# Two layers mixing attention, gated delta recurrence and pooling, then feed-forward

A Trainium2 kernel in raw Bass, and a series of changes to it. Each change is traced through the code, then its result is given.

The kernel runs `DEPTH` = 2 layers as one hardware loop on each of five queues: `sync` moves data, `gpsimd` and `scalar` split operands into low and high parts, `vector` does elementwise work and `tensor` multiplies. Weight units pass through a ring of `RING` = 3 slots in `stg`, `wh` and `wl`, counted by `w_loaded`, `w_hi`, `w_lo` and `unit_done`. Each layer normalizes `h`, projects it, mixes it by attention, recurrence and pooling, adds the result, and then runs a feed-forward part. PSUM is used as four pairs of banks tracked by `pair_free` and `job_done`, while `h` is stored to `h_dram` and reloaded twice a layer. All ordering between engines comes from semaphores, whose targets inside the layer loop are computed from `layer` and the step index.

## The inputs

The reference program's inputs, by name, type and shape:

~~~text
x: float32 [1, 1024, 1024]
pre_mix_norm: float32 [2, 1024]
post_mix_norm: float32 [2, 1024]
pre_ffn_norm: float32 [2, 1024]
post_ffn_norm: float32 [2, 1024]
w_in: float32 [2, 1024, 2064]
pool_w: float32 [2, 4, 64, 64]
pool_scale: float32 [2, 256]
q_norm: float32 [2, 64]
k_norm: float32 [2, 64]
gdn_conv: float32 [2, 5, 768]
gdn_a_log: float32 [2, 2, 4]
gdn_dt_bias: float32 [2, 2, 4]
gdn_norm: float32 [2, 64]
w_out: float32 [2, 1024, 1024]
w_up: float32 [2, 1024, 5632]
ffn_conv: float32 [2, 3, 5632]
w_down: float32 [2, 2816, 1024]
~~~

## The kernel

This version passes the check below. Parts that the changes do not touch are left out, as marked.

~~~python
from contextlib import ExitStack
import numpy as np
import concourse.bass as bass
from concourse import mybir
F32 = mybir.dt.float32
F32R = mybir.dt.float32r
ACT = mybir.ActivationFunctionType
ALU = mybir.AluOpType
AX = mybir.AxisListType
P = 128
DEPTH, T, D = 2, 1024, 1024
KT = D // P
HALF = T // 2
EPS = 1e-6
HD = 64
NQT = 4
NCH = 16
CH = 64
NDP = 4
FT = 22
PARTS = FT // 2
POOL_T, Q_T, K_T, V_T, GK_T, GQ_T, GV_T, Z_T = 0, 2, 6, 7, 8, 10, 12, 14
IN_ORDER = [GK_T, GK_T + 1, GQ_T, GQ_T + 1, GV_T, GV_T + 1, "gates", Z_T, Z_T + 1, K_T, V_T,
            Q_T, Q_T + 1, Q_T + 2, Q_T + 3, POOL_T, POOL_T + 1]
Y_TILES = [POOL_T, POOL_T + 1, Q_T, Q_T + 1, Q_T + 2, Q_T + 3, Z_T, Z_T + 1]
MIX_T = 8
N_IN, N_OUT = len(IN_ORDER), KT
N_FFN = 2 * FT + FT
N_S2 = N_OUT + N_FFN
N_UNITS = N_IN + N_S2
RING = 3
IN_USES = [len(range(s, N_IN, RING)) for s in range(RING)]
SLOT_USES = [IN_USES[s] + len(range(s, N_S2, RING)) for s in range(RING)]
V_NORM, V_PSCALE, V_QN, V_KN, V_GCONV, V_GN, V_FCONV = 0, 32, 34, 35, 36, 66, 67
V_ALOG, V_DT = V_FCONV + 3 * 2 * FT, V_FCONV + 3 * 2 * FT + 1
NV = V_DT + 1
def _plan():
    uses, jobs, at = [0] * 4, [0] * 4, {}
    def add(name, pair, job, times=1):
        at[name] = (pair, uses[pair], jobs[pair])
        uses[pair] += times
        jobs[pair] += times if job else 0
# ... lines 43 to 46 left out
    def job(name):
        add(name, 2 + flip[0], True)
        flip[0] ^= 1
# ... lines 50 to 70 left out
MIX_JOBS = {
# ... lines 72 to 81 left out
USE, PAIR_USES, PAIR_JOBS = _plan()
HN_TILES = [GK_T, GK_T + 1, GQ_T, GQ_T + 1, K_T, Q_T, Q_T + 1, Q_T + 2, Q_T + 3]
CONST_COLS = 9 * P + 24
H_POOL = [1, 3, 5]
H_VECTOR = [k for k in range(KT) if k not in H_POOL]
PADW = 16
OWED_SLOT = (N_OUT + 3) % RING
def build(nc, x_in, weights, vecs, pool_w, consts, tables, edges_in, out, h_dram, n_dram, t_dram, b_dram):
    with ExitStack() as ctx:
        KB = 1024
        base = 1152
        R1, R2, R3, RW = base, base + 64 * KB, base + 128 * KB, base + 160 * KB
        RC = RW + 36 * KB
        cursor = [RC]
        def at(name, shape, dt, off):
            return nc.alloc_sbuf_tensor_at(name, shape, dt, offset=off)
        def small(name, shape, dt=F32):
            n = int(np.prod(shape[1:])) * 4
            off = cursor[0]
            cursor[0] += (n + 31) // 32 * 32
            return at(name, shape, dt, off)
# ... lines 103 to 161 left out
        TMP = 600
        tmp = small("solve_tmp", [P, TMP])
        assert cursor[0] <= 229368, cursor[0]
        ps = nc.alloc_psum_tensor("ps", [P, 8, HALF], F32)
        def sem(name):
            return ctx.enter_context(nc.semaphore(name))
# ... lines 168 to 249 left out
        def unit(stream, u, it=0, stride=0):
            s = u % RING
            return s, (IN_USES[s] if stream else 0) + u // RING + it * (stride // RING)
        def pair_before(layer, name, extra=0):
            q, n, _ = USE[name]
            return pair_free[q], layer * PAIR_USES[q] + n + extra
        def job_at(layer, name, extra=0):
            q, _, n = USE[name]
            return job_done[q], layer * PAIR_JOBS[q] + n + extra + 1
        def pair_after(layer, name):
            return pair_before(layer, name, 1)
        def banks(name):
            q = USE[name][0]
            return ps[:, 2 * q:2 * q + 2, :].rearrange("p a t -> p (a t)")
        def bank(q, half):
            return ps[:, 2 * q + half, :]
        def halves(half):
            return slice(half * HALF, (half + 1) * HALF)
        def h_tile(subs, k):
            if k in H_POOL:
                return h_pool, len(H_POOL) * subs + H_POOL.index(k) + 1
            return h_tiles, len(H_VECTOR) * subs + H_VECTOR.index(k) + 1
        def cols(c, n=1):
            return slice(c * CH, (c + n) * CH)
        def flat(ap):
            return ap.rearrange("p a f -> p (a f)")
        def bank_pair(q):
            return ps[:, 2 * q:2 * q + 2, :].rearrange("p a t -> p (a t)")
        def ffn_tap(f, which, tap):
            return vec[:, bass.ds(V_FCONV + 3 * which * FT + 3 * f + tap, 1)]
        def down_jobs(layer, q, parts):
            return layer * PAIR_JOBS[q] + USE[("down", q - 2)][2] + 4 * parts
        def inst(dp, t):
            return dp * NCH + (t if dp < 2 else NCH - 1 - t)
        block = ctx.enter_context(nc.Block())
        @block.sync
        def _(sp):
# ... lines 287 to 290 left out
            def load(layer, stream, u, it=0, stride=0):
                s, n = unit(stream, u, it, stride)
                if stream:
                    sp.wait_ge(w_lo[s], (layer + 1) * SLOT_USES[s] + (n - SLOT_USES[s]))
                else:
                    sp.wait_ge(w_lo[s], layer * SLOT_USES[s] + n)
                row = layer * N_UNITS + (N_IN if stream else 0) + u + it * stride
                sp.dma_start(stg[:, s, :], weights[bass.ds(row, 1)].rearrange("a p n -> (a p) n"))\
                  .then_inc(w_loaded[s], 16)
            with sp.Fori(0, DEPTH) as layer:
                for u in range(RING):
                    load(layer, 0, u)
                sp.wait_ge(h_tiles, 10 * layer + 5)
                sp.dma_start(vec[:], vecs[bass.ds(layer, 1)].rearrange("a p n -> (a p) n")).then_inc(vec_in, 16)
                sp.dma_start(pw[:].rearrange("p a n -> p (a n)"), pool_w[bass.ds(layer, 1)].rearrange("a p n -> (a p) n")).then_inc(vec_in, 16)
                sp.wait_ge(sq_added, 32 * layer + 8)
                sp.dma_start(h_dram, h[:]).then_inc(h_out, 16)
                sp.wait_ge(x_lo_odd, 12 * layer + 4)
                sp.wait_ge(x_lo_even, 12 * layer + 4)
                sp.dma_start(proj[:, 0:2, :], tables).then_inc(tab_in, 16)
                with sp.Fori(0, 4) as it:
                    for j in range(RING):
                        load(layer, 0, 3 + j, it, RING)
                for u in range(15, N_IN):
                    load(layer, 0, u)
# ... lines 316 to 331 left out
                sp.wait_ge(t_out, 32 * (layer + 1))
                for d in range(2):
                    for e in range(2):
                        sp.dma_start(tt[64 * e:64 * e + 64, 32 * d:32 * d + 32, :],
                                     t_dram[d * 64 + e * 32:d * 64 + e * 32 + 32].rearrange("i p f -> p i f"))\
                          .then_inc(t_back, 16)
                sp.wait_ge(y_ready, 8 * (layer + 1))
                for u in range(RING):
                    load(layer, 1, u)
                sp.wait_ge(h_out, 32 * layer + 16)
                sp.wait_ge(ygdn, 2 * layer + 2)
                sp.dma_start(h[:], h_dram).then_inc(h_back, 16)
                for u in range(RING, 13):
                    load(layer, 1, u)
                sp.wait_ge(sq_added, 32 * layer + 24)
                sp.dma_start(h_dram, h[:]).then_inc(h_out, 16)
                load(layer, 1, 13)
                with sp.Fori(0, (N_S2 - 14) // RING) as it:
                    for j in range(RING):
                        load(layer, 1, 14 + j, it, RING)
                sp.wait_ge(h_out, 32 * layer + 32)
                sp.wait_ge(hid_lo, FT * layer + FT)
                sp.wait_ge(hid_hi, FT * layer + FT)
                sp.dma_start(h[:], h_dram).then_inc(h_back, 16)
            for k in range(KT):
                sp.wait_ge(*h_tile(2 * DEPTH, k))
                sp.dma_start(out[:, k, :], h[:, k, :]).then_inc(out_done, 16)
            sp.wait_ge(out_done, 16 * KT)
        @block.gpsimd
        def _(pool):
            def split_lo(layer, stream, u, it=0, stride=0):
                s, n = unit(stream, u, it, stride)
                pool.wait_ge(w_hi[s], layer * SLOT_USES[s] + n + 1)
                pool.tensor_tensor(wl[:, s, :], stg[:, s, :], wh[:, s, :].bitcast(F32), ALU.subtract)\
                    .then_inc(w_lo[s], 1)
            def x_lo_tiles(layer, n, src):
                for k in range(1, KT, 2):
                    pool.wait_ge(x_hi, 24 * layer + 8 * n + k + 1)
                    pool.tensor_tensor(xs[:, 1, k, :], src(k), xs[:, 0, k, :].bitcast(F32), ALU.subtract)\
                        .then_inc(x_lo_odd, 1)
            def add_mixed(layer, sub):
                for n, k in enumerate(H_POOL):
                    pool.wait_ge(mixed, 3 * (2 * layer + sub) + n + 1)
                    pool.tensor_tensor(h[:, k, :], h[:, k, :], proj[:, MIX_T + k, :], ALU.add).then_inc(h_pool, 1)
            with pool.Fori(0, DEPTH) as layer:
                for u in range(2):
                    split_lo(layer, 0, u)
                x_lo_tiles(layer, 0, lambda k: nxf[:, k % 4, :])
                split_lo(layer, 0, 2)
                with pool.Fori(0, 4) as it:
                    for j in range(RING):
                        split_lo(layer, 0, 3 + j, it, RING)
                split_lo(layer, 0, 15)
                pool.wait_ge(n_back, 16 * (layer + 1))
                pool.wait_ge(beta_ready, layer + 1)
                pool.tensor_tensor(sys_[:], sys_[:], beta_n[:].unsqueeze(1).to_broadcast([P, CH, CH]), ALU.mult)
                for j in range(1, CH - 1):
# ... lines 389 to 409 left out
                A, B = pad[:, 0, :], pad[:, 1, :]
                for gi in range(2):
# ... lines 412 to 427 left out
                    for r, S in ((slice(0, 64), B), (slice(64, P), A)):
                        S = S[r, c:c + T]
# ... lines 430 to 438 left out
                pool.drain()
                pool.wait_ge(y_ready, 8 * (layer + 1))
                pool.wait_ge(sc_exp, layer + 1)
                for pr in range(2):
# ... lines 443 to 445 left out
                                       proj[:, GK_T + dp % 2, :].rearrange("p (c f) -> p c f", f=CH),
                                       skg[:, dp, :].unsqueeze(2).to_broadcast([P, NCH, CH]), ALU.mult)\
                        .then_inc(kg_ready, 1)
                for u in range(2):
                    split_lo(layer, 1, u)
                x_lo_tiles(layer, 1, lambda k: proj[:, Y_TILES[k], :])
                for u in range(2, 10):
                    split_lo(layer, 1, u)
                add_mixed(layer, 0)
                x_lo_tiles(layer, 2, lambda k: nxf[:, k % 4, :])
                split_lo(layer, 1, 10)
                with pool.Fori(0, (N_S2 - 11) // RING) as it:
                    for j in range(RING):
                        split_lo(layer, 1, 11 + j, it, RING)
                add_mixed(layer, 1)
        @block.scalar
        def _(act):
            def split_hi(layer, stream, u, it=0, stride=0):
                s, n = unit(stream, u, it, stride)
                act.wait_ge(w_loaded[s], 16 * (layer * SLOT_USES[s] + n + 1))
                act.wait_ge(unit_done[s], layer * SLOT_USES[s] + n)
                act.activation(wh[:, s, :], stg[:, s, :], ACT.Copy).then_inc(w_hi[s], 1)
            def wait_unit(layer, stream, u, it=0, stride=0):
                s, n = unit(stream, u, it, stride)
                act.wait_ge(unit_done[s], layer * SLOT_USES[s] + n + 1)
            def square(layer, norm, k, src):
                act.wait_ge(sq_added, 32 * layer + 8 * norm + (k - 1 if norm or k >= 2 else 0))
                sq = late_work if norm == 3 else proj
                act.activation(sq[:, k % 2, :], src, ACT.Square).then_inc(sq_ready, 1)
            def squares_of_h(layer, sub):
                for k in range(KT):
                    act.wait_ge(*h_tile(2 * layer + sub, k))
                    square(layer, 2 * sub, k, h[:, k, :])
            def rsqrt_row(layer, name, row=nrs):
                s, v = job_at(layer, name)
                act.wait_ge(s, v)
                act.activation(row, banks(name), ACT.Ln, scale=1.0 / D, bias=eps1[:, 0:1])\
                    .then_inc(pair_free[USE[name][0]], 1)
                act.drain()
                act.activation(row, row, ACT.Exp, scale=-0.5).then_inc(rs_ready, 1)
            def x_hi_norm(layer, sub):
                for k in range(KT):
                    act.wait_ge(xf_ready, 16 * layer + 8 * sub + k + 1)
                    act.activation(xs[:, 0, k, :], nxf[:, k % 4, :], ACT.Copy).then_inc(x_hi, 1)
            act.wait_ge(consts_in, 32)
            act.wait_ge(consts_made, 2)
            act.preload_act_table_set("natural_log_exp_and_others")
            with act.Fori(0, DEPTH) as layer:
                for u in range(2):
                    split_hi(layer, 0, u)
                squares_of_h(layer, 0)
                rsqrt_row(layer, "norm0")
                x_hi_norm(layer, 0)
                act.wait_ge(vec_in, 32 * (layer + 1))
                with act.Fori(0, 2) as it:
                    for j in range(RING):
                        split_hi(layer, 0, j + 2, it, RING)
                        wait_unit(layer, 0, j, it, RING)
# ... lines 504 to 524 left out
                def hn_square(j):
                    act.drain()
                    if j >= 3:
                        act.wait_ge(hn_done, 9 * layer + j - 2)
                    act.activation(wk[:, j % 3, :], proj[:, HN_TILES[j], :], ACT.Square).then_inc(hsq_ready, 1)
                def hn_rsqrt(j):
                    s, v = job_at(layer, ("hn", j))
# ... lines 532 to 538 left out
                def token_major(name, t):
                    s, v = job_at(layer, name)
                    act.wait_ge(s, v)
                    act.activation(proj[:, t, :], banks(name), ACT.Copy).then_inc(pair_free[USE[name][0]], 1)
                def q_hi_split(i, e, part):
                    r = slice(64 * e, 64 * e + 64)
                    out = qa[64 * part:64 * part + 64, e, :]
                    ins = act.activation(out, proj[r, bass.ds(Q_T + i, 1), :].rearrange("p a t -> p (a t)"), ACT.Copy)
                    if part == 1:
                        ins.then_inc(q_hi, 1)
                def copy_unit(u):
                    if u + 2 < N_IN:
                        split_hi(layer, 0, u + 2)
                    wait_unit(layer, 0, u)
                    act.activation(proj[:, IN_ORDER[u], :], banks(("in", u)), ACT.Copy).then_inc(pair_free[u % 2], 1)
                hn_square(0)
                copy_unit(7)
# ... lines 556 to 600 left out
                copy_unit(16)
                act.activation(ka[0:64, 0, :], proj[0:64, K_T, :], ACT.Copy).then_inc(kv_hi, 1)
                act.activation(ka[64:P, 1, :], proj[64:P, K_T, :], ACT.Copy).then_inc(kv_hi, 1)
                act.activation(ka[0:64, 1, :], proj[64:P, K_T, :], ACT.Copy)
                act.wait_ge(va_ones, layer + 1)
# ... lines 606 to 608 left out
                act.activation(va[:, :, 0, 0:HD], vt[:, :, 0, :], ACT.Copy)
                act.activation(va[:, :, 1, HD:P], vt[:, :, 1, :], ACT.Copy).then_inc(pair_free[USE["vt"][0]], 1)
                for part in range(2):
                    q_hi_split(0, 1, part)
# ... lines 613 to 617 left out
                def probabilities(n, kt):
                    act.wait_ge(score_ready, 8 * n + kt + 1)
                    act.wait_ge(pv_done, 8 * n + kt - 1 if kt else 8 * n)
                    act.activation(prob[:, kt % 2, :], bank_pair(1 + kt % 2), ACT.Exp, scale=HD ** -0.5)\
                       .then_inc(prob_ready, 1)
                def first_of_next(n):
                    act.wait_ge(score_ready, 8 * n + 9)
                    act.wait_ge(pv_done, 8 * n + 7)
                    act.activation(prob[:, 0, :], bank_pair(1), ACT.Exp, scale=HD ** -0.5).then_inc(prob_ready, 1)
                def head(i, e, ahead):
                    n = 8 * layer + 2 * i + e
                    for kt in range(2, 8):
                        probabilities(n, kt)
                    if ahead >= 1:
                        first_of_next(n)
                    if ahead >= 2:
                        for part in range(2):
                            q_hi_split(i + 1, e, part)
                    if ahead >= 1:
                        probabilities(n + 1, 1)
                    r, o = slice(64 * e, 64 * e + 64), slice(64 - 64 * e, 128 - 64 * e)
                    act.wait_ge(o_copied, n + 1)
                    act.activation(rinv[r, :], ocp[o, :], ACT.Ln)
                    act.drain()
                    act.activation(rinv[r, :], rinv[r, :], ACT.Exp, scale=-1.0).then_inc(rinv_ready, 1)
# ... lines 643 to 654 left out
                       .then_inc(pair_free[USE[("pool", g)][0]], 1)
                for dp in range(NDP):
                    s, v = job_at(layer, ("u", dp))
                    act.wait_ge(s, v)
                    act.activation(u_all[:, :, dp, :], banks(("u", dp)).rearrange("p (c f) -> p c f", f=CH), ACT.Copy)\
                       .then_inc(pair_free[USE[("u", dp)][0]], 1)
                for g in range(2):
                    act.activation(proj[:, Z_T + g, :], proj[:, Z_T + g, :], ACT.Silu)
                act.preload_act_table_set("natural_log_exp_and_others")
                for u in range(2):
                    split_hi(layer, 1, u)
                for t in range(NCH):
                    act.wait_ge(ot_ready, NCH * layer + t + 1)
                    for d, c in ((0, t), (1, NCH - 1 - t)):
                        ins = act.activation(of[:, 2 * d:2 * d + 2, c, :],
                                             ps[:, 2 + 2 * (t % 2):4 + 2 * (t % 2), cols(d)],
                                             ACT.Copy)
                    ins.then_inc(ot_out, 1)
                act.wait_ge(y_ready, 8 * (layer + 1))
                def y_hi(k):
                    if k >= 6:
                        act.wait_ge(ygdn, 2 * layer + k - 5)
                    act.activation(xs[:, 0, k, :], proj[:, Y_TILES[k], :], ACT.Copy).then_inc(x_hi, 1)
                def output_rsqrt(g):
                    s, v = job_at(layer, ("gn", g))
                    act.wait_ge(s, v)
                    r = of[:, 2 + g, :, :].rearrange("p c f -> p (c f)")
                    act.activation(r, banks(("gn", g)), ACT.Ln, scale=1.0 / HD, bias=eps1[:, 0:1])\
                       .then_inc(pair_free[USE[("gn", g)][0]], 1)
                    act.drain()
                    act.activation(r, r, ACT.Exp, scale=-0.5).then_inc(ors, 1)
                y_hi(0)
                for g in range(2):
                    act.wait_ge(osum, 2 * layer + g + 1)
                    act.activation(opnd[:, g, :], of[:, g, :, :].rearrange("p c f -> p (c f)"), ACT.Square)\
                       .then_inc(osq_ready, 1)
                for k in (1, 2):
                    y_hi(k)
                output_rsqrt(0)
                y_hi(3)
                output_rsqrt(1)
                for k in range(4, KT):
                    y_hi(k)
                for u in range(N_OUT):
                    split_hi(layer, 1, u + 2)
                    wait_unit(layer, 1, u)
                    if u == 0:
                        act.wait_ge(x_lo_even, 12 * layer + 8)
                        act.wait_ge(x_lo_odd, 12 * layer + 8)
                    act.wait_ge(sq_added, 32 * layer + 8 + u - 1)
                    act.activation(nsq[:, u % 2, :], banks(("out", u)), ACT.Square).then_inc(sq_ready, 1)
                    act.activation(proj[:, MIX_T + u, :], banks(("out", u)), ACT.Copy).then_inc(pair_free[u % 2], 1)
                rsqrt_row(layer, "comb0")
                squares_of_h(layer, 1)
# ... lines 709 to 711 left out
                def up_part(p, par, u, it, stride):
                    for b in range(2):
# ... lines 714 to 717 left out
                        wait_unit(layer, 1, g, it, stride)
                        act.wait_ge(prod_done, nf - 1 if stride else FT * layer)
                        act.activation(cg[:, b, :], bank_pair(0), ACT.Copy, scale=ffn_tap(f, 0, 1)).then_inc(gate_centre, 1)
                        act.wait_ge(*pair_before(layer, "gate", f + 1))
                        act.activation(cg[:, b, :], cg[:, b, :], ACT.Gelu_apprx_tanh).then_inc(gelu_done, 1)
                        split_hi(layer, 1, v + 2, it, stride)
                        wait_unit(layer, 1, v, it, stride)
                        act.activation(cv[:, b, :], bank_pair(1), ACT.Copy, scale=ffn_tap(f, 1, 1)).then_inc(val_centre, 1)
                        act.wait_ge(prod_done, nf + 1)
                        act.wait_ge(job_done[3], down_jobs(layer, 3, p - 1 if stride else 0))
                        act.activation(hid[:, 2 * par + b, 0, :], pr_[:, b, :], ACT.Copy).then_inc(hid_hi, 1)
                up_part(0, 0, N_OUT, 0, 0)
                with act.Fori(0, (PARTS - 1) // 2) as it:
# ... lines 731 to 741 left out
        def _(dve):
            def wait_unit(layer, stream, u, it=0, stride=0):
                s, n = unit(stream, u, it, stride)
                dve.wait_ge(unit_done[s], layer * SLOT_USES[s] + n + 1)
            def free(name):
                return pair_free[USE[name][0]]
            def wait_job(layer, name):
                dve.wait_ge(*job_at(layer, name))
            def norm_col(norm, k):
                return vec[:, V_NORM + 8 * norm + k:V_NORM + 8 * norm + k + 1]
            def add_square(layer, norm, work, k):
                sq, acc = work[:, 0:2, :], work[:, 2, :]
                if k == 0:
                    return
                dve.drain()
                dve.wait_ge(sq_ready, 32 * layer + 8 * norm + k + 1)
                if k == 1:
                    dve.tensor_tensor(acc, sq[:, 0, :], sq[:, 1, :], ALU.add).then_inc(sq_added, 2)
                else:
                    dve.tensor_tensor(acc, acc, sq[:, k % 2, :], ALU.add).then_inc(sq_added, 1)
            def x_lo_tile(layer, n, k, src):
                dve.wait_ge(x_hi, 24 * layer + 8 * n + k + 1)
                dve.tensor_tensor(xs[:, 1, k, :], src, xs[:, 0, k, :].bitcast(F32), ALU.subtract)\
                   .then_inc(x_lo_even, 1)
            def norm_x(layer, sub):
                dve.wait_ge(rs_ready, 4 * layer + 2 * sub + 1)
                for k in range(KT):
                    if k >= 4:
                        dve.wait_ge(x_hi, 24 * layer + 16 * sub + k - 3)
                        if k % 2 == 1:
                            dve.wait_ge(x_lo_odd, 12 * layer + 8 * sub + (k - 3) // 2)
                    if k in H_POOL:
                        dve.wait_ge(*h_tile(2 * layer + sub, k))
                    dve.scalar_tensor_tensor(nxf[:, k % 4, :], h[:, k, :], norm_col(2 * sub, k), nrs, ALU.mult, ALU.mult)\
                       .then_inc(xf_ready, 1)
                    if k % 2 == 1:
                        x_lo_tile(layer, 2 * sub, k - 1, nxf[:, (k - 1) % 4, :])
            def combine(layer, sub, rs):
                dve.wait_ge(rs_ready, 4 * layer + 2 * sub + 2)
                dve.wait_ge(h_back, 16 * (2 * layer + sub + 1))
                for k in range(KT + 1):
                    if k < KT:
                        m = proj[:, MIX_T + k, :]
                        ins = dve.scalar_tensor_tensor(m, m, norm_col(2 * sub + 1, k), rs, ALU.mult, ALU.mult)
                        if k in H_POOL:
                            ins.then_inc(mixed, 1)
                    if k > 0 and k - 1 not in H_POOL:
                        dve.drain()
                        dve.tensor_tensor(h[:, k - 1, :], h[:, k - 1, :], proj[:, MIX_T + k - 1, :], ALU.add)\
                           .then_inc(h_tiles, 1)
# ... lines 792 to 794 left out
            for k in range(KT):
                dve.wait_ge(h_in[k // 2], 16)
                dve.memset(started[:, 0:1] if k in H_VECTOR else started[:, 2:3], 0.0)\
                   .then_inc(h_pool if k in H_POOL else h_tiles, 1)
                dve.drain()
            with dve.Fori(0, DEPTH) as layer:
# ... lines 801 to 860 left out
                def by_chunk(ap):
                    return ap.rearrange("p (c f) -> p c f", f=CH)
# ... lines 863 to 922 left out
                def q_lo_split(i, e, n):
                    r = slice(64 * e, 64 * e + 64)
                    dve.wait_ge(q_hi, n + 1)
                    dve.tensor_tensor(qb[0:64, e, :], proj[r, bass.ds(Q_T + i, 1), :].rearrange("p a t -> p (a t)"),
                                      qa[r, e, :].bitcast(F32), ALU.subtract).then_inc(q_lo, 1)
                def maxima(e, n, pairs=1, first=0, last=8):
                    for qt in range(first, last):
                        b = 2 * (qt % pairs)
                        dve.wait_ge(smax_ready, 8 * n + qt + 1)
                        dve.reduce_max(nmax[:, e, qt:qt + 1], ps[:, b:b + 2, :], AX.XY, negate=True).then_inc(smax_used, 1)
                    if last < 8:
                        return
                    dve.wait_ge(mt_ready, n + 1)
                    dve.tensor_tensor(qb[64:72, e, :].rearrange("p (a b) -> p a b", b=P),
                                      ps[0:8, 0, 0:P].unsqueeze(1).to_broadcast([8, 8, P]),
                                      mask8[0:8].unsqueeze(2).to_broadcast([8, 8, P]), ALU.mult).then_inc(mrow_ready, 1)
# ... lines 939 to 948 left out
                dve.tensor_copy(kb[64:72].rearrange("p e (a b) -> p (e a) b", b=P), ones[64:72, :].unsqueeze(1).to_broadcast([8, 16, P]))\
                   .then_inc(kv_ready, 1)
                maxima(0, 8 * layer, pairs=2, first=4)
                dve.wait_ge(kv_hi, 2 * layer + 2)
                dve.tensor_tensor(ka[64:P, 1, :], proj[64:P, K_T, :], ka[64:P, 1, :].bitcast(F32), ALU.subtract)
                dve.tensor_copy(kb[0:64, 1, :], proj[64:P, K_T, :]).then_inc(kv_ready, 1)
                def head(i, e, ahead):
                    n = 8 * layer + 2 * i + e
                    if ahead >= 1:
                        maxima(1 - e, n + 1, first=1)
                    dve.drain()
                    dve.wait_ge(pv_done, 8 * n + 8)
                    dve.tensor_copy(ocp[:], bank_pair(3)).then_inc(o_copied, 1)
                    if ahead >= 2:
                        q_lo_split(i + 1, e, n + 2)
                        maxima(e, n + 2, last=1)
                    r = slice(64 * e, 64 * e + 64)
                    dve.drain()
                    dve.wait_ge(rinv_ready, n + 1)
                    dve.tensor_tensor(proj[r, bass.ds(Q_T + i, 1), :].rearrange("p a t -> p (a t)"),
                                      ocp[r, :], rinv[r, :], ALU.mult).then_inc(y_ready, 1)
                q_lo_split(0, 1, 8 * layer + 1)
                maxima(1, 8 * layer + 1, last=1)
                with dve.Fori(0, NQT - 1) as i:
                    head(i, 0, 2)
                    head(i, 1, 2)
                head(NQT - 1, 0, 1)
                head(NQT - 1, 1, 0)
                dve.drain()
                dve.wait_ge(pooled, 2 * (layer + 1))
                def operand(i):
                    dp = i // 2
                    src, by = ((GK_T, skb), (GV_T, gp))[i % 2 == 0]
                    dve.tensor_tensor(by_chunk(opnd[:, i % 3, :]), by_chunk(proj[:, src + dp % 2, :]),
                                      by[:, dp, :].unsqueeze(2).to_broadcast([P, NCH, CH]), ALU.mult).then_inc(opnd_ready, 1)
                def w_out(dp):
                    wait_job(layer, ("w", dp))
                    dve.tensor_copy(wt[:, dp * NCH:(dp + 1) * NCH, :], by_chunk(banks(("w", dp))))\
                       .then_inc(free(("w", dp)), 1)
# ... lines 988 to 1000 left out
                def by_dp(b):
                    return ps[:, b, 0:NDP * CH].rearrange("p (a f) -> p a f", f=CH)
# ... lines 1003 to 1009 left out
                        dve.tensor_tensor(decayed[:], state[:, t % 2], glt[:, t, :].unsqueeze(2).to_broadcast([P, NDP, CH]), ALU.mult)
                    dve.wait_ge(ws_ready, NCH * layer + t + 1)
                    dve.tensor_tensor(v_new[:, t % 2], u_all[:, t], by_dp(0), ALU.subtract).then_inc(vnew_ready, 1)
                    if t < NCH - 1:
                        dve.wait_ge(su_ready, (NCH - 1) * layer + t + 1)
                        dve.tensor_tensor(state[:, (t + 1) % 2], decayed[:], by_dp(1), ALU.add).then_inc(st_ready, 1)
                dve.wait_ge(ot_out, NCH * (layer + 1))
                for gi in range(2):
                    dve.tensor_tensor(of[:, gi], of[:, gi], of[:, 2 + gi], ALU.add).then_inc(osum, 1)
                for k in (0, 2):
                    x_lo_tile(layer, 1, k, proj[:, Y_TILES[k], :])
                for gi in range(2):
                    if gi == 1:
                        x_lo_tile(layer, 1, 4, proj[:, Y_TILES[4], :])
                    dve.wait_ge(ors, 2 * layer + gi + 1)
                    o = of[:, gi].rearrange("p c f -> p (c f)")
                    dve.scalar_tensor_tensor(o, o, vec[:, V_GN:V_GN + 1], of[:, 2 + gi].rearrange("p c f -> p (c f)"), ALU.mult, ALU.mult)
                    dve.drain()
                    dve.tensor_tensor(proj[:, Z_T + gi, :], proj[:, Z_T + gi, :], o, ALU.mult).then_inc(ygdn, 1)
                x_lo_tile(layer, 1, 6, proj[:, Y_TILES[6], :])
                for k in range(KT):
                    add_square(layer, 1, proj, k)
                combine(layer, 0, nrs)
                norm_x(layer, 1)
                dve.memset(proj[:, MIX_T:MIX_T + KT, :], 0.0)
                dve.wait_ge(h_out, 32 * layer + 32)
                def conv3(which, f, buf):
                    acc = bank_pair(which)
                    dve.scalar_tensor_tensor(buf[:, 1:T], acc[:, 0:T - 1], ffn_tap(f, which, 0), buf[:, 1:T], ALU.mult, ALU.add)
                    dve.drain()
                    dve.scalar_tensor_tensor(buf[:, 0:T - 1], acc[:, 1:T], ffn_tap(f, which, 2), buf[:, 0:T - 1], ALU.mult, ALU.add)\
                       .then_inc(pair_free[which], 1)
# ... lines 1042 to 1065 left out
                def add_down(p, m):
                    q = 2 + m % 2
                    dve.wait_ge(job_done[q], down_jobs(layer, q, p) + m // 2 + 1)
                    o = proj[:, MIX_T + m, :]
                    dve.tensor_tensor(o, o, bank_pair(q), ALU.add).then_inc(pair_free[q], 1)
                up_part(0, 0)
                with dve.Fori(0, (PARTS - 1) // 2) as it:
                    for par in (1, 0):
                        p = 2 * it + (2 - par)
                        up_part(p, par, p - 1)
                dve.drain()
                for m in range(KT):
                    add_down(PARTS - 1, m)
                    if m >= 1:
                        add_square(layer, 3, late_work, m - 1)
                add_square(layer, 3, late_work, KT - 1)
                combine(layer, 1, late_work[:, 3, :])
        @block.tensor
        def _(pe):
            def wait_free(layer, name, extra=0):
                pe.wait_ge(*pair_before(layer, name, extra))
            def wait_weights(layer, stream, u, it=0, stride=0):
                s, n = unit(stream, u, it, stride)
                pe.wait_ge(w_hi[s], layer * SLOT_USES[s] + n + 1)
                pe.wait_ge(w_lo[s], layer * SLOT_USES[s] + n + 1)
            def wait_x(layer, n, k):
                pe.wait_ge(x_hi, 24 * layer + 8 * n + k + 1)
                if k % 2 == 0:
                    pe.wait_ge(x_lo_even, 12 * layer + 4 * n + k // 2 + 1)
                else:
                    pe.wait_ge(x_lo_odd, 12 * layer + 4 * n + k // 2 + 1)
# ... lines 1097 to 1119 left out
            def per_head(products):
                for n, (lhsT, rhs, out, r) in enumerate(products):
                    if n == 0:
                        ins = pe.matmul(out[:], lhsT(2), rhs, start=True, stop=True)
                    else:
                        ins = pe.matmul(out[r], lhsT(1), rhs, start=True, stop=True)
                return ins
            def chunk_job(layer, name, operands, order=range(NCH)):
# ... lines 1128 to 1135 left out
                per_head(products).then_inc(job_done[q], 1)
            def norm_sum(layer, name, norm, acc, owed_slot=None):
                pe.wait_ge(sq_added, 32 * layer + 8 * norm + 8)
                wide_job(layer, name, ones, acc, owed_slot)
            def squares_sum(layer, name, norm):
                wait_free(layer, name)
                q = USE[name][0]
                for k in range(KT):
                    pe.wait_ge(sq_ready, 32 * layer + 8 * norm + k + 1)
                    for half in range(2):
                        ins = pe.matmul(bank(q, half), ones, proj[:, k % 2, halves(half)], start=(k == 0), stop=(k == KT - 1))
                        if half == (k < KT - 1):
                            ins.then_inc(sq_added, 1)
                ins.then_inc(job_done[q], 1)
            def mix_job(layer, name):
# ... lines 1151 to 1189 left out
            with pe.Fori(0, DEPTH) as layer:
# ... lines 1191 to 1195 left out
                for u in range(6, N_IN):
                    wait_free(layer, ("in", u))
                    project(layer, 0, u, u % 2)
                    for name in MIX_JOBS.get(u, []):
                        if name[0] != "egq":
                            mix_job(layer, name)
                def raw_maxima(e, n, qt, pairs=1):
                    if qt == 0:
                        pe.wait_ge(q_hi, n + 1)
                    if pairs == 1 or qt >= 2:
                        pe.wait_ge(smax_used, 8 * n + qt - (pairs - 1))
                    for half in range(2):
                        ins = pe.matmul(bank(qt % pairs, half), qa[:, e, qt * P:(qt + 1) * P], ka[:, e, halves(half)], start=True, stop=True)
                    ins.then_inc(smax_ready, 1)
                def transpose_maxima(e, n):
                    pe.wait_ge(smax_used, 8 * n + 8)
                    pe.matmul(ps[0:8, 0, 0:P], nmax[:, e, :], ident, start=True, stop=True).then_inc(mt_ready, 1)
# ... lines 1213 to 1219 left out
                def scores(e, kt):
# ... lines 1221 to 1225 left out
                    ins.then_inc(score_ready, 1)
                def head(i, e, last):
                    n = 8 * layer + 2 * i + e
                    for kt in range(1, 8):
                        pe.wait_ge(prob_ready, 8 * n + kt - 1)
                        scores(e, kt)
                        if kt == 1:
                            pe.wait_ge(kv_ready, 3 * layer + 3)
                        if not last and kt <= 6:
                            raw_maxima(1 - e, n + 1, (0, 1, 3, 4, 6, 7)[kt - 1])
                        if not last and kt == 7:
                            transpose_maxima(1 - e, n + 1)
                        values(e, n, kt - 1)
                        if not last and kt in (2, 4):
                            raw_maxima(1 - e, n + 1, kt // 2 * 3 - 1)
                    if not last:
                        pe.wait_ge(q_lo, n + 2)
                        pe.wait_ge(mrow_ready, n + 2)
                        pe.wait_ge(prob_ready, 8 * n + 7)
                        scores(1 - e, 0)
                    values(e, n, 7)
# ... lines 1247 to 1264 left out
                head(NQT - 1, 1, True)
                pe.wait_ge(y_ready, 8 * (layer + 1))
                for g in range(2):
                    pe.wait_ge(vec_in, 32 * (layer + 1))
# ... lines 1269 to 1284 left out
                for t in range(NCH):
# ... lines 1286 to 1288 left out
                    per_head([(lambda n, dp=dp, r=r: flat(wt[r, inst(dp, t):inst(dp, t) + n, :]), state[r, t % 2, dp, :], ps[:, 0, c], r)
                              for dp, r, c in pairs]).then_inc(ws_ready, 1)
                    def output(dp, r, of_state):
                        o = ps[r, 2 + 2 * (t % 2) + dp % 2, cols(dp // 2)]
                        if of_state:
                            return pe.matmul(o, state[r, t % 2, dp, :], qg[r, inst(dp, t), :], start=True, stop=False)
                        return pe.matmul(o, v_new[r, t % 2, dp, :], att[r, inst(dp, t), :], start=False, stop=True)
# ... lines 1296 to 1298 left out
                    if t < NCH - 1:
                        per_head([(lambda n, dp=dp, r=r: flat(kg[r, inst(dp, t):inst(dp, t) + n, :]), v_new[r, t % 2, dp, :], ps[:, 1, c], r)
                                  for dp, r, c in pairs]).then_inc(su_ready, 1)
                    else:
                        pe.matmul(ps[:, 1, 0:CH], flat(kg[0:64, 0:2, :]), v_new[0:64, t % 2, 0, :], start=True, stop=True)
# ... lines 1304 to 1307 left out
                for gi in range(2):
                    pe.wait_ge(osq_ready, 2 * layer + gi + 1)
                    wide_job(layer, ("gn", gi), bones, opnd[:, gi, :])
                pe.wait_ge(ot_out, NCH * (layer + 1))
# ... lines 1312 to 1324 left out
                def down(p, par, u, it=0, stride=0, owed=False):
                    for b in range(2):
                        wait_weights(layer, 1, u + b, it, stride) if b == 0 else None
                    pe.wait_ge(hid_hi, FT * layer + 2 * p + 2)
                    pe.wait_ge(hid_lo, FT * layer + 2 * p + 2)
# ... lines 1330 to 1393 left out
    def gates(first):
        cols = np.full(64, -1)
        for d in range(2):
            for pair in range(2):
                for e in range(2):
                    cols[32 * d + 2 * e + pair] = first + 4 * d + 2 * pair + e
        return cols
# ... lines 1401 to 1415 left out
    def by_output(m):
        n = m.shape[2] // P
        return m.reshape(DEPTH, KT, P, n, P).transpose(0, 3, 2, 1, 4).reshape(DEPTH, n, P, T)
# ... lines 1419 to 1450 left out
def kernel(**inputs):
# ... lines 1452 to 1468 left out
    args = [nc.dram_tensor(n, a.shape, F32, kind="ExternalInput").ap() for n, a in arrays.items()]
    out = nc.dram_tensor("out", (P, KT, T), F32, kind="ExternalOutput").ap()
    h_dram = nc.dram_tensor("h_dram", (P, KT, T), F32, kind="Internal").ap()
    n_dram = nc.dram_tensor("n_dram", (P, CH, CH), F32, kind="Internal").ap()
    t_dram = nc.dram_tensor("t_dram", (P, CH, CH), F32, kind="Internal").ap()
    b_dram = nc.dram_tensor("b_dram", (2, 4, T), F32, kind="Internal").ap()
# ... lines 1475 to 1479 left out
~~~

## The check

Each version is built for the chip and then run in the instruction-level simulator with its race detector on. The run must end, and the outputs must be finite and agree with the reference within bounds. A version can fail by a data race (a PSUM bank conflict among them), a semaphore race, a deadlock, NaN or inf, wrong values, a read of memory that it has not written, or a refusal by the build. The simulator fills memory that was never written with NaN and refuses most reads of bytes that still belong to an earlier tile.

## Change 1, to the kernel above

~~~diff
--- before.py
+++ after.py
@@ -489,8 +489,8 @@
                     act.activation(xs[:, 0, k, :], nxf[:, k % 4, :], ACT.Copy).then_inc(x_hi, 1)
             act.wait_ge(consts_in, 32)
             act.wait_ge(consts_made, 2)
-            act.preload_act_table_set("natural_log_exp_and_others")
             with act.Fori(0, DEPTH) as layer:
+                act.preload_act_table_set("natural_log_exp_and_others")
                 for u in range(2):
                     split_hi(layer, 0, u)
                 squares_of_h(layer, 0)
@@ -661,8 +661,6 @@
                 for g in range(2):
                     act.activation(proj[:, Z_T + g, :], proj[:, Z_T + g, :], ACT.Silu)
                 act.preload_act_table_set("natural_log_exp_and_others")
-                for u in range(2):
-                    split_hi(layer, 1, u)
                 for t in range(NCH):
                     act.wait_ge(ot_ready, NCH * layer + t + 1)
                     for d, c in ((0, t), (1, NCH - 1 - t)):
@@ -670,12 +668,13 @@
                                              ps[:, 2 + 2 * (t % 2):4 + 2 * (t % 2), cols(d)],
                                              ACT.Copy)
                     ins.then_inc(ot_out, 1)
-                act.wait_ge(y_ready, 8 * (layer + 1))
-                def y_hi(k):
-                    if k >= 6:
-                        act.wait_ge(ygdn, 2 * layer + k - 5)
-                    act.activation(xs[:, 0, k, :], proj[:, Y_TILES[k], :], ACT.Copy).then_inc(x_hi, 1)
-                def output_rsqrt(g):
+                for u in range(2):
+                    split_hi(layer, 1, u)
+                for g in range(2):
+                    act.wait_ge(osum, 2 * layer + g + 1)
+                    act.activation(opnd[:, g, :], of[:, g, :, :].rearrange("p c f -> p (c f)"), ACT.Square)\
+                       .then_inc(osq_ready, 1)
+                for g in range(2):
                     s, v = job_at(layer, ("gn", g))
                     act.wait_ge(s, v)
                     r = of[:, 2 + g, :, :].rearrange("p c f -> p (c f)")
@@ -683,18 +682,11 @@
                        .then_inc(pair_free[USE[("gn", g)][0]], 1)
                     act.drain()
                     act.activation(r, r, ACT.Exp, scale=-0.5).then_inc(ors, 1)
-                y_hi(0)
-                for g in range(2):
-                    act.wait_ge(osum, 2 * layer + g + 1)
-                    act.activation(opnd[:, g, :], of[:, g, :, :].rearrange("p c f -> p (c f)"), ACT.Square)\
-                       .then_inc(osq_ready, 1)
-                for k in (1, 2):
-                    y_hi(k)
-                output_rsqrt(0)
-                y_hi(3)
-                output_rsqrt(1)
-                for k in range(4, KT):
-                    y_hi(k)
+                act.wait_ge(y_ready, 8 * (layer + 1))
+                for k in range(KT):
+                    if k >= 6:
+                        act.wait_ge(ygdn, 2 * layer + k - 5)
+                    act.activation(xs[:, 0, k, :], proj[:, Y_TILES[k], :], ACT.Copy).then_inc(x_hi, 1)
                 for u in range(N_OUT):
                     split_hi(layer, 1, u + 2)
                     wait_unit(layer, 1, u)
@@ -749,15 +741,13 @@
                 dve.wait_ge(*job_at(layer, name))
             def norm_col(norm, k):
                 return vec[:, V_NORM + 8 * norm + k:V_NORM + 8 * norm + k + 1]
-            def add_square(layer, norm, work, k):
+            def add_squares(layer, norm, work):
                 sq, acc = work[:, 0:2, :], work[:, 2, :]
-                if k == 0:
-                    return
-                dve.drain()
-                dve.wait_ge(sq_ready, 32 * layer + 8 * norm + k + 1)
-                if k == 1:
-                    dve.tensor_tensor(acc, sq[:, 0, :], sq[:, 1, :], ALU.add).then_inc(sq_added, 2)
-                else:
+                dve.wait_ge(sq_ready, 32 * layer + 8 * norm + 2)
+                dve.tensor_tensor(acc, sq[:, 0, :], sq[:, 1, :], ALU.add).then_inc(sq_added, 2)
+                for k in range(2, KT):
+                    dve.drain()
+                    dve.wait_ge(sq_ready, 32 * layer + 8 * norm + k + 1)
                     dve.tensor_tensor(acc, acc, sq[:, k % 2, :], ALU.add).then_inc(sq_added, 1)
             def x_lo_tile(layer, n, k, src):
                 dve.wait_ge(x_hi, 24 * layer + 8 * n + k + 1)
@@ -1016,19 +1006,16 @@
                 dve.wait_ge(ot_out, NCH * (layer + 1))
                 for gi in range(2):
                     dve.tensor_tensor(of[:, gi], of[:, gi], of[:, 2 + gi], ALU.add).then_inc(osum, 1)
-                for k in (0, 2):
+                for k in (0, 2, 4):
                     x_lo_tile(layer, 1, k, proj[:, Y_TILES[k], :])
                 for gi in range(2):
-                    if gi == 1:
-                        x_lo_tile(layer, 1, 4, proj[:, Y_TILES[4], :])
                     dve.wait_ge(ors, 2 * layer + gi + 1)
                     o = of[:, gi].rearrange("p c f -> p (c f)")
                     dve.scalar_tensor_tensor(o, o, vec[:, V_GN:V_GN + 1], of[:, 2 + gi].rearrange("p c f -> p (c f)"), ALU.mult, ALU.mult)
                     dve.drain()
                     dve.tensor_tensor(proj[:, Z_T + gi, :], proj[:, Z_T + gi, :], o, ALU.mult).then_inc(ygdn, 1)
                 x_lo_tile(layer, 1, 6, proj[:, Y_TILES[6], :])
-                for k in range(KT):
-                    add_square(layer, 1, proj, k)
+                add_squares(layer, 1, proj)
                 combine(layer, 0, nrs)
                 norm_x(layer, 1)
                 dve.memset(proj[:, MIX_T:MIX_T + KT, :], 0.0)
@@ -1076,9 +1063,7 @@
                 dve.drain()
                 for m in range(KT):
                     add_down(PARTS - 1, m)
-                    if m >= 1:
-                        add_square(layer, 3, late_work, m - 1)
-                add_square(layer, 3, late_work, KT - 1)
+                add_squares(layer, 3, late_work)
                 combine(layer, 1, late_work[:, 3, :])
         @block.tensor
         def _(pe):
~~~

The change loads the activation table set inside the layer loop, moves two `split_hi` calls behind the copies to `of` and the output normalization ahead of the `y_hi` copies, and gathers the `add_square` steps into `add_squares`. Two things are to be checked: whether the waits on `osum`, `ors`, `x_hi` and `ygdn` form no cycle between engines, and whether `square` and `add_squares` still alternate properly through `sq_ready` and `sq_added`.

The scalar engine's order is now: copies to `of`, two `split_hi` calls, both output squares after `osum`, both `Ln` and `Exp` pairs raising `ors`, then eight `x_hi` copies. The vector engine raises `osum` twice before it waits on the others. Its tiles 0, 2 and 4 need `x_hi` up to 24 * layer + 13, and copies 0 to 5 bring 24 * layer + 14 without `ygdn`. It then takes both `ors` counts and raises `ygdn` twice, which releases copies 6 and 7 and so its tile 6. On Pool the `kg_ready` products precede the `split_lo` calls that await the later `w_hi`. Each wait points backwards in this chain, so no cycle exists.

`add_squares` waits for two squares, raises `sq_added` by 2, then by 1 for k = 2 to 7, which makes 8 per norm. Square k waits for the norm's base plus k - 1; its slot held square k - 2, already added at that count. Squares 0 and 1 need no more than the previous norm's total. In norm 3 the eight `add_down` steps wait on `job_done` alone. The alternation holds.

Verdict: it passes the check.

Result: the version passed the check.

## Change 2, on top of change 1

~~~diff
--- before.py
+++ after.py
@@ -452,7 +452,7 @@
                 for u in range(2, 10):
                     split_lo(layer, 1, u)
                 add_mixed(layer, 0)
-                x_lo_tiles(layer, 2, lambda k: nxf[:, k % 4, :])
+                x_lo_tiles(layer, 2, lambda k: nxf[:, k % 2, :])
                 split_lo(layer, 1, 10)
                 with pool.Fori(0, (N_S2 - 11) // RING) as it:
                     for j in range(RING):
@@ -486,7 +486,7 @@
             def x_hi_norm(layer, sub):
                 for k in range(KT):
                     act.wait_ge(xf_ready, 16 * layer + 8 * sub + k + 1)
-                    act.activation(xs[:, 0, k, :], nxf[:, k % 4, :], ACT.Copy).then_inc(x_hi, 1)
+                    act.activation(xs[:, 0, k, :], nxf[:, k % 2, :], ACT.Copy).then_inc(x_hi, 1)
             act.wait_ge(consts_in, 32)
             act.wait_ge(consts_made, 2)
             with act.Fori(0, DEPTH) as layer:
~~~

The change indexes `nxf` by `k % 2` instead of `k % 4` in `x_hi_norm` and in the second-norm `x_lo_tiles` call. Two things are to be checked: whether every reader of `nxf` takes tile `k` from the slot where `norm_x` wrote it, and whether the `x_hi` and `x_lo_odd` waits in `norm_x` keep each slot from being overwritten before its last read.

`norm_x` writes tile k into `nxf[:, k % 4, :]`, and `x_lo_tile` and the first-norm `x_lo_tiles` read `k % 4`. `x_hi_norm` now reads `k % 2`. Tiles 0, 1, 4 and 5 have the same slot under both rules, but copies 2, 3, 6 and 7 take slots 0 and 1, where other tiles were written. Reader and writer disagree, so those high parts are wrong.

In layer 0, copy 3 waits for `xf_ready` 4 and then reads slot 1. `norm_x` also writes tile 5 into slot 1. Before that write it waits for `x_hi` 5 - 3 = 2 and `x_lo_odd` 1, and `x_lo_tile` for tile 2 has already waited for `x_hi` 3. Copies 0 to 2 are therefore finished, which also covers the tile 4 write into slot 0. Copy 3 would need `x_hi` 4, and no wait asks for it.

The write of tile 5 races with the scalar engine's read. It is met here, in the first norm, before the wrong high parts can reach `out` and be compared.

Verdict: it fails with a data race.

Result: the version failed with a data race.

~~~text
RaceCondition: Single-core race (core 0)
WRITE(proj_56) without proper synchronization with prior op READ(proj_56) which is Activation instruction #16, but this WRITE is only synchronized with Activation instructions through #15.
Prior Instruction I-1296 : ACT Activation wait:S[xf_ready]>=R[Activation_tmp_1293] out=[dt.float32r@xs_49_set+3072:[[16384, 128], [1, 1024]]] in=[dt.float32@proj_56_set+5120:[[16384, 128], [1, 1024]], 0, 1, 0] func=ActivationFunctionType.Copy  update:S[x_hi]++1
[cut]
~~~

## Change 3, to the kernel above

~~~diff
--- before.py
+++ after.py
@@ -303,7 +303,7 @@
                 sp.wait_ge(h_tiles, 10 * layer + 5)
                 sp.dma_start(vec[:], vecs[bass.ds(layer, 1)].rearrange("a p n -> (a p) n")).then_inc(vec_in, 16)
                 sp.dma_start(pw[:].rearrange("p a n -> p (a n)"), pool_w[bass.ds(layer, 1)].rearrange("a p n -> (a p) n")).then_inc(vec_in, 16)
-                sp.wait_ge(sq_added, 32 * layer + 8)
+                sp.wait_ge(xf_ready, 16 * layer + 8)
                 sp.dma_start(h_dram, h[:]).then_inc(h_out, 16)
                 sp.wait_ge(x_lo_odd, 12 * layer + 4)
                 sp.wait_ge(x_lo_even, 12 * layer + 4)
@@ -338,12 +338,12 @@
                 sp.wait_ge(y_ready, 8 * (layer + 1))
                 for u in range(RING):
                     load(layer, 1, u)
+                sp.wait_ge(ygdn, 2 * (layer + 1))
                 sp.wait_ge(h_out, 32 * layer + 16)
-                sp.wait_ge(ygdn, 2 * layer + 2)
                 sp.dma_start(h[:], h_dram).then_inc(h_back, 16)
                 for u in range(RING, 13):
                     load(layer, 1, u)
-                sp.wait_ge(sq_added, 32 * layer + 24)
+                sp.wait_ge(xf_ready, 16 * layer + 16)
                 sp.dma_start(h_dram, h[:]).then_inc(h_out, 16)
                 load(layer, 1, 13)
                 with sp.Fori(0, (N_S2 - 14) // RING) as it:
~~~

The change makes both stores of `h` to `h_dram` wait on `xf_ready` instead of `sq_added`, and swaps the `ygdn` and `h_out` waits before the first reload. Two things are to be checked: whether `norm_x` can reach each `xf_ready` count without a transfer queued behind that wait, and whether every tile of `h` is final and unmodified while each store reads it.

`norm_x` reads `h`, `vec` and `nrs` and waits on `rs_ready`, `x_hi`, `x_lo_odd` and `h_tile`. Before the first changed wait, `sync` has issued units 0 to 2, `vec` and `pw`, and Pool's first `x_lo_tiles` follows only units 0 and 1. Before the second, `sync` issues units up to 12, and loading unit 12 needs `w_lo` of unit 9. Pool splits units 2 to 9 before `add_mixed` and `x_lo_tiles(layer, 2, ...)`. Unit 13, which needs unit 10, is queued behind. Both counts are reachable.

Each `norm_x` raises `xf_ready` 8 times. It waits for `h_tile` on tiles 1, 3 and 5; the other five come from the vector engine's own `combine` or its `h_in` waits. At the eighth count every tile is final. The first reload waits for `h_out` 32 * layer + 16, the second reload and the vector engine's feed-forward part wait for 32 * layer + 32, and `combine` writes only after `h_back`. The Trainium skill's page "DMA: Bandwidth & Descriptors" states that the full 16 means all data has landed. The swapped `ygdn` and `h_out` waits must both hold before the same reload, so their order changes nothing.

Verdict: it passes the check.

Result: the version passed the check.
